# A change to a kernel

A Trainium2 kernel in Tile. Each change is traced through the code before it is run; then its result is given, and at the end why.

## The inputs

From the reference program:

~~~python
D_MODEL = 1024
BATCH = 1
SEQ = 2048
DEPTH = 1
DEC_BATCH = 8
DEC_SEQ = 1
PAST_LEN = 16384
PAGE_SIZE = 128
N_META = 16
POOL_WIDTH = D_MODEL // 2
POOL_WINDOWS = (2, 4, 8, 16)
POOL_GROUPS = len(POOL_WINDOWS)
POOL_GROUP_IN = POOL_WIDTH // POOL_GROUPS
POOL_GROUP_OUT = D_MODEL // POOL_GROUPS
POOL_HIST = max(POOL_WINDOWS) - 1
SSM_WIDTH = D_MODEL // 2
SSM_GROUP_CH = 16
SSM_GROUPS = SSM_WIDTH // SSM_GROUP_CH
SSM_STATE = 64
D_FF = 2816
CONV_W = 3
RMS_EPS = 1e-6
DT_MIN = 1e-3
DT_MAX = 1e-1
IN_COLS = POOL_WIDTH + SSM_WIDTH + 2 * D_MODEL
kernel_name = "hybrid_pool_s5_convffn_decode_step"
_first_inputs = setup_inputs
_narrow_inputs = setup_inputs
~~~

The reference program's inputs, by name, type and shape:

~~~text
x_prompt: float32 [1, 2048, 1024]
x_sample: float32 [8, 1, 1024]
state_pool: float32 [1, 8, 15, 512]
state_ssm_re: float32 [1, 8, 32, 64]
state_ssm_im: float32 [1, 8, 32, 64]
state_conv: float32 [1, 8, 2, 2816]
meta_tokens: float32 [16, 1024]
norm1_g: float32 [1, 1024]
w_in: float32 [1, 1024, 3072]
pool_w: float32 [1, 4, 128, 256]
pool_scale: float32 [1, 1024]
ssm_A_re: float32 [1, 32, 64]
ssm_A_im: float32 [1, 32, 64]
ssm_log_dt: float32 [1, 32]
ssm_B_re: float32 [1, 32, 64, 16]
ssm_B_im: float32 [1, 32, 64, 16]
ssm_C_re: float32 [1, 32, 16, 64]
ssm_C_im: float32 [1, 32, 16, 64]
ssm_D: float32 [1, 512]
w_glu: float32 [1, 512, 2048]
w_out: float32 [1, 1024, 1024]
norm2_g: float32 [1, 1024]
w_up: float32 [1, 1024, 5632]
conv_w: float32 [1, 3, 2816]
conv_b: float32 [1, 2816]
w_down: float32 [1, 2816, 1024]
norm_f_g: float32 [1024]
~~~

## The kernel

This version passes the check below. Parts that the changes do not touch are left out, as marked.

~~~python
import math
from contextlib import ExitStack
import concourse.bass as bass
import concourse.tile as tile
from concourse import mybir
from concourse.masks import make_identity
from concourse._compat import with_exitstack
F32 = mybir.dt.float32
F32R = mybir.dt.float32r
BF16 = mybir.dt.bfloat16
I32 = mybir.dt.int32
AF = mybir.ActivationFunctionType
ALU = mybir.AluOpType
MUL, ADD, SUB, MAX = ALU.mult, ALU.add, ALU.subtract, ALU.max
PSUM = bass.MemoryType.PSUM
DRAM = bass.MemoryType.DRAM
P = 128
D = 1024
KT = 8
DFF = 2816
NF = 22
NMETA = 16
NS = 8
EPS = 1e-6
G = 32
TC = 8
NCH = 258
UC = 16 + NCH
YC = 8 + NCH
MAGIC = 12582912.0
PIECES = [(0, 280), (280, 664), (664, 1048), (1048, 1432), (1432, 1816), (1816, 2072)]
PARTS = [(0, 1), (2, 3, 4, 5)]
SKIP = 14
NG = 2072 - SKIP
GP_PIECES = [(0, 266), (266, 650), (650, 1034), (1034, 1418), (1418, 1802), (1802, 2058)]
# ... lines 36 to 41 stand in the diff
    return math.ldexp(round(math.ldexp(m, n)), e - n)
INV2PI = 0.15915494309189535
C1 = _bits(INV2PI, 12)
C2 = _bits(INV2PI - C1, 12)
C3 = INV2PI - C1 - C2
LN2H = _bits(math.log(2.0), 12)
LN2L = math.log(2.0) - LN2H
@with_exitstack
def hybrid_kernel(ctx, tc, x_prompt, x_sample, state_pool, state_re, state_im, state_conv, meta,
                  norm1_g, w_in, pool_w, pool_scale, A_re, A_im, log_dt, B_re, B_im, C_re, C_im,
                  ssm_D, w_glu, w_out, norm2_g, w_up, conv_w, conv_b, w_down, norm_f_g,
                  y_p, y_s, pool_p, re_p, im_p, conv_p, pool_s, re_s, im_s, conv_s,
                  dbg=None, stop=None):
    nc = tc.nc
    V, S, T, GP = nc.vector, nc.scalar, nc.tensor, nc.gpsimd
    dma, gdma = nc.sync.dma_start, nc.gpsimd.dma_start
# ... lines 58 to 60 left out
    w_in, w_glu, w_out, w_up, w_down = w_in[0], w_glu[0], w_out[0], w_up[0], w_down[0]
    pool_w = pool_w[0]
    def pool(name, bufs=1, space=None, side=None):
        kw = dict(name=name, bufs=bufs)
        if space is not None:
            kw["space"] = space
        if side is not None:
            kw["side"] = side
        if space is not DRAM:
            kw["reuse_waits"] = "tile"
        return tc.tile_pool(**kw)
    const = ctx.enter_context(pool("const"))
    wctx = ctx.enter_context(ExitStack())
    wpool = wctx.enter_context(pool("wpool", side="right"))
    psum = ctx.enter_context(pool("psum", space=PSUM))
    dram = ctx.enter_context(pool("dram", space=DRAM))
    def bank(tag, name):
        return psum.tile([P, 512], F32, tag=tag, name=name, bufs=4)
    U1 = dram.tile([512, TC, UC], F32, name="U1")
    Y1 = dram.tile([512, TC, YC], F32, name="Y1")
    UP = dram.tile([512, 16 + 2064], F32, name="UP")
    PD = dram.tile([D, NG], F32, name="PD")
    GS = dram.tile([D, NG], F32, name="GS")
    TZ = dram.tile([G, P, P], F32, name="TZ")
# ... lines 85 to 91 stand in the diff
    colv = const.tile([P, 112], F32, name="colv")
    c_scale, c_cb, c_cw = 16, 24, 46
    warm = const.tile([P, 1], F32, name="warm")
    S.activation(warm, ident[:, 0:1], AF.Square)
    def col(i):
        return colv[:, i:i + 1]
    def split(raw, hi, lo, eng=None):
        S.copy(hi, raw)
        return (eng or V).tensor_tensor(lo, raw, hi.bitcast(F32), op=SUB)
    def load_w(srcs, name):
        raw = wpool.tile([P, 1024], F32, tag="raw", name=f"raw_{name}", bufs=2)
        hi = wpool.tile([P, 1024], F32R, tag="whi", name=f"whi_{name}", bufs=3)
        lo = wpool.tile([P, 1024], F32R, tag="wlo", name=f"wlo_{name}", bufs=3)
        n = 0
        for a, k, src in srcs:
            c = src.shape[-1]
            dst = raw[:, 0:k * (1024 // k)].rearrange("p (k c) -> p k c", k=k)[:, :, a:a + c]
            dma(dst, src)
        split(raw, hi, lo)
        return hi, lo
    def mm3(ps, wh, wl, xh, xl, start, stop):
        T.matmul(ps, wh, xh, start=start, stop=False)
        T.matmul(ps, wh, xl, start=False, stop=False)
        T.matmul(ps, wl, xh, start=False, stop=stop)
    def rest_parts(x, src, r):
        S.copy(x[:, :, 0:r], src)
        V.tensor_tensor(x[:, :, 32:32 + r], src, x[:, :, 0:r].bitcast(F32), op=SUB)
    def rest_products(ps, x, wh, wl, start, stop):
        if not stop:
            T.matmul(ps[0:64, :], x, wh, start=start, stop=False)
        T.matmul(ps[0:32, :], x[:, 0:32], wl, start=False, stop=False)
        if stop:
            T.matmul(ps[0:64, :], x, wh, start=False, stop=True)
    def rest_add(pl, x, ps, r, name):
        t = pl.tile([32, 512], F32, tag="rest", name=f"rest_{name}", bufs=1)[0:r]
        S.copy(t, ps[32:32 + r, :])
        V.tensor_tensor(x, ps[0:r, :], x, op=ADD)
        V.tensor_tensor(x, t, x, op=ADD)
    def rsqrt(pl, out, ss, n, name):
        v = pl.tile([P, 8], F32, tag="rs_v", name=f"rv_{name}", bufs=2)[:, :n]
        h = pl.tile([P, 8], F32, tag="rs_h", name=f"rh_{name}", bufs=2)[:, :n]
        t = pl.tile([P, 8], F32, tag="rs_t", name=f"rt_{name}", bufs=2)[:, :n]
        iy = pl.tile([P, 8], I32, tag="rs_i", name=f"ri_{name}", bufs=2)[:, :n]
        V.tensor_scalar(v, ss, 1.0 / D, EPS, op0=MUL, op1=ADD)
        V.tensor_scalar(h, v, -0.5, None, op0=MUL)
        V.tensor_scalar(iy, v.bitcast(I32), 1, None, op0=ALU.logical_shift_right)
# ... lines 138 to 143 left out
    def transpose_split(src, m, hi, lo, off, name):
        for q in range(2):
            ps = bank("B", f"ptr_{name}_{q}")
            v = ps.rearrange("p (k c) -> p k c", k=4)
            for k in range(4):
                kt = 4 * q + k
                T.transpose(v[:, k, 0:m], src[0:m, kt * P:(kt + 1) * P], ident[0:m, 0:m])
            dst = hi[:, 4 * q:4 * q + 4, off:off + m]
            S.copy(dst, v[:, :, 0:m])
            V.tensor_tensor(lo[:, 4 * q:4 * q + 4, off:off + m], v[:, :, 0:m], dst.bitcast(F32), op=SUB)
    gsc = ctx.enter_context(ExitStack())
    h1pool = gsc.enter_context(pool("h1pool"))
    evac = gsc.enter_context(pool("evac"))
    h0ctx = ExitStack()
    h0pool = h0ctx.enter_context(pool("h0pool"))
    hT = []
    for j, (a, b) in enumerate(PIECES):
        hp = h0pool if j in PARTS[0] else h1pool
        hT.append((hp.tile([P, KT, b - a], F32R, name=f"hTh{j}"), hp.tile([P, KT, b - a], F32R, name=f"hTl{j}")))
    usp = evac.tile([P, 4, NS], F32, name="usp")
    ssum = evac.tile([P, 4, NS], F32, name="ssum")
    psamp = evac.tile([16, 512], F32, name="psamp")
    xctx = ExitStack()
    xpool = xctx.enter_context(pool("xpool", side="right"))
    g1B = xpool.tile([P, D], F32, name="g1B")
    def norm_piece(j):
        a, b = PIECES[j]
        tiles = []
        off = 0
        if j == 0:
            tiles.append((0, 24, None))
            off = 24
        while off < b - a:
            tiles.append((off, P, a + off - 24))
            off += P
        ss = xpool.tile([P, 4], F32, tag="ss", name=f"ss_{j}", bufs=2)
        rs = xpool.tile([P, 4], F32, tag="rs", name=f"rs_{j}", bufs=2)
        xs = []
        if j == 0:
            V.memset(ss[:, 0:1], 1.0)
        for i, (o, m, p0) in enumerate(tiles):
            xt = xpool.tile([P, D], F32, tag="xt", name=f"xt_{j}_{i}", bufs=4)
            if p0 is None:
# ... lines 187 to 189 left out
            else:
                dma(xt, x_prompt[p0:p0 + P, :])
            junk = xpool.tile([P, D], BF16, tag="junk", name=f"junk_{j}_{i}", bufs=1)
            S.activation(junk[0:m], xt[0:m], AF.Square, accum_out=ss[0:m, i:i + 1])
            xs.append(xt)
        if j == 0:
            dma(g1B, norm1_g[0].partition_broadcast(P))
        rsqrt(xpool, rs[:, 0:len(tiles)], ss[:, 0:len(tiles)], len(tiles), f"n1_{j}")
        for i, (o, m, p0) in enumerate(tiles):
# ... lines 199 to 203 left out
    def proj(ps, w, j, skip=0):
        hi, lo = w
        xh, xl = hT[j]
# ... lines 207 to 212 left out
    def u_ssm(m, j, w):
# ... lines 214 to 228 left out
        else:
            nch = n // TC
            c0 = 16 + (a - 8) // TC
# ... lines 232 to 234 left out
    def u_pool(m, j, w):
# ... lines 236 to 240 left out
        rows = UP[m * P:(m + 1) * P, :]
# ... lines 242 to 262 left out
    vrow = xpool.tile([P, P], F32, tag="sr", name="vrow", bufs=2)
# ... lines 264 to 281 left out
    for r0 in range(0, 352, P):
        n = min(P, 352 - r0)
        sr = xpool.tile([P, P], F32, tag="sr", name=f"sr_{r0}", bufs=2)
# ... lines 285 to 308 left out
    def pool_d(g, j):
# ... lines 310 to 317 left out
        while step < w:
            nxt = gpool.tile([P, 400], F32, tag=f"s{step % 3}", name=f"s_{g}_{j}_{step}", bufs=1)
            lo = 2 * step - 1
# ... lines 321 to 335 left out
    def gate_pool(g, part):
        pr = gpool.tile([P, 256], F32, tag="pwr", name=f"pwr_{g}_{part}", bufs=1)
        ph = gpool.tile([P, 256], F32R, tag="pwh", name=f"pwh_{g}_{part}", bufs=2)
        pl = gpool.tile([P, 256], F32R, tag="pwl", name=f"pwl_{g}_{part}", bufs=2)
# ... lines 340 to 342 left out
        for j in PARTS[part]:
# ... lines 344 to 346 left out
            for i in range(2):
# ... lines 348 to 355 left out
                c0 = a + skip - SKIP
                nc.scalar.dma_start(PD[m * P:(m + 1) * P, c0:c0 + n], sg[:, 0:n])
                yield
    def gate_ssm(m, part):
        w = w_in_tile(16 + m, f"gs{part}_{m}")
        for j in PARTS[part]:
# ... lines 362 to 368 left out
            c0 = a + skip - SKIP
# ... lines 370 to 384 left out
    def ssm_setup():
# ... lines 386 to 395 left out
        for i, dst in enumerate((lr, li)):
# ... lines 397 to 415 left out
        dt, th, mg = t32("dt"), t32("th"), t32("mg")
        exp(dt, ld)
        V.tensor_tensor(th, li, dt, op=MUL)
        V.tensor_tensor(er, lr, dt, op=MUL)
# ... lines 420 to 422 left out
        R = tp.tile([P, G, 9], F32, name="R")
# ... lines 424 to 430 left out
        tl, A, s, ph, pl = t32("tl"), t32("A"), t32("s"), t32("ph"), t32("pl")
        V.tensor_copy(thr, th)
        tH = thr.bitcast(F32)
        V.tensor_tensor(tl, th, tH, op=SUB)
# ... lines 435 to 438 left out
        V.tensor_scalar(A, tH, C1, None, op0=MUL)
        frac(A, er)
        V.tensor_scalar(s, th, C3, None, op0=MUL)
        V.scalar_tensor_tensor(s, tl, C2, s, op0=MUL, op1=ADD)
        V.scalar_tensor_tensor(s, tH, C2, s, op0=MUL, op1=ADD)
        V.scalar_tensor_tensor(s, tl, C1, s, op0=MUL, op1=ADD)
        V.tensor_scalar(ph, A, 768.0, None, op0=ADD)
        V.tensor_scalar(ph, ph, 768.0, None, op0=SUB)
        V.tensor_tensor(A, A, ph, op=SUB)
        V.tensor_tensor(pl, A, s, op=ADD)
        ph8, pl8 = t32("ph8"), t32("pl8")
        V.tensor_scalar(ph8, ph, 8.0, None, op0=MUL)
        frac(ph8, er)
        V.tensor_scalar(pl8, pl, 8.0, None, op0=MUL)
# ... lines 453 to 489 left out
        V.tensor_tensor(den, lr, lr, op=MUL)
        V.tensor_tensor(t, li, li, op=MUL)
        V.tensor_tensor(den, den, t, op=ADD)
        V.reciprocal(den, den)
        V.tensor_scalar(nr, ar, 1.0, None, op0=SUB)
        V.tensor_tensor(qr, nr, lr, op=MUL)
        V.tensor_tensor(t, ai, li, op=MUL)
        V.tensor_tensor(qr, qr, t, op=ADD)
        V.tensor_tensor(qr, qr, den, op=MUL)
        V.tensor_tensor(qi, ai, lr, op=MUL)
        V.tensor_tensor(t, nr, li, op=MUL)
        V.tensor_tensor(qi, qi, t, op=SUB)
        V.tensor_tensor(qi, qi, den, op=MUL)
# ... lines 503 to 509 left out
        V.tensor_tensor(cr, cr, ct, op=SUB)
        V.tensor_tensor(ci, Y[:, :, 1:9], qrb, op=MUL)
        V.tensor_tensor(ct, X[:, :, 1:9], qib, op=MUL)
        V.tensor_tensor(ci, ci, ct, op=ADD)
# ... lines 514 to 523 left out
        for c in range(2):
            rows = slice(c * P, (c + 1) * P)
# ... lines 526 to 541 left out
        V.tensor_tensor(AH, AH, hs, op=ADD)
# ... lines 543 to 550 left out
        for _ in gate_ssm(m, 0):
            pass
    for g in range(4):
        for _ in gate_pool(g, 0):
# ... lines 555 to 557 left out
    BA = wk.tile([P, G, 16], F32, name="BA")
# ... lines 559 to 561 left out
    for dst, src in ((BA, B_re), (BB, B_im)):
        for i in range(2):
            dma(dst[i * 64:(i + 1) * 64], src[0].rearrange("g n p -> n g p"))
    for dst, src in ((CA, C_re), (CB, C_im)):
# ... lines 566 to 573 left out
    def wt(g, shape, tag, bufs=1):
        return wk.tile(shape, F32, tag=tag, name=f"{tag}_{g}", bufs=bufs)
# ... lines 576 to 579 left out
        GP.tensor_tensor(dst, dst, t, op=op)
# ... lines 581 to 619 left out
        V.tensor_tensor(cosT, c1, c2, op=MUL)
        V.tensor_tensor(tt, s1, s2, op=MUL)
        V.tensor_tensor(cosT, cosT, tt, op=SUB)
        tu = wt(g, [P, 17, 16], "tu")
        GP.tensor_tensor(sinT, s1, c2, op=MUL)
        GP.tensor_tensor(tu, c1, s2, op=MUL)
        GP.tensor_tensor(sinT, sinT, tu, op=ADD)
        h.update(u=u, tp=tp_, kc=kc, co=cosT.rearrange("p a b -> p (a b)")[:, 0:NCH], si=sinT.rearrange("p a b -> p (a b)")[:, 0:NCH])
    def ssm_states(g):
        h = held[g]
        u, co, si = h["u"], h.pop("co"), h.pop("si")
# ... lines 631 to 639 left out
        V.tensor_tensor(ga, pc, co, op=MUL)
        turned(gb, pc)
        V.tensor_tensor(ga, ga, gb, op=SUB)
# ... lines 643 to 653 left out
        py = bank("B", f"pyo_{g}")
# ... lines 655 to 687 left out
    for c in range(2):
        rows = slice(c * P, (c + 1) * P)
# ... lines 690 to 710 left out
    def z_piece(j):
# ... lines 712 to 715 left out
        c0 = 10 + (a + o - 10) // TC
# ... lines 717 to 736 left out
    def glu(i, w, js):
        wh, wl = w
        for j in js:
# ... lines 740 to 756 left out
            GP.tensor_tensor(m[:, 0:n], m[:, 0:n], gt[:, 0:n], op=MUL)
# ... lines 758 to 760 left out
    for i, _ in enumerate(units):
# ... lines 762 to 766 left out
    wo = octx.enter_context(pool("wo"))
    zs = zctx.enter_context(pool("zs", side="right"))
    zy = zctx.enter_context(pool("zy2", side="right"))
    wo_ = [[wo.tile([P, KT, 512], F32R, name=f"wo{n}0") for n in "hl"]]
    wo.tile([P, 64], F32, name="wo_gap")
    wo_.append([wo.tile([P, KT, 512], F32R, name=f"wo{n}1") for n in "hl"])
    def w_out_tile(i):
        raw = zs.tile([P, D], F32, tag="raw", name=f"wor_{i}", bufs=2)
        dma(raw, w_out[i * P:(i + 1) * P, :])
        for h in range(2):
            split(raw[:, 512 * h:512 * (h + 1)], wo_[h][0][:, i, :], wo_[h][1][:, i, :])
# ... lines 778 to 783 left out
    for i in range(2, KT):
        glu(i, glu_w(i), range(6))
        w_out_tile(i - 2)
    for i in range(6, KT):
# ... lines 788 to 791 left out
    upA = fctx.enter_context(pool("upA", side="right"))
    bctx = ExitStack()
    bpool = bctx.enter_context(pool("bpool", side="right"))
    nctx = ExitStack()
    ost = nctx.enter_context(pool("ost", side="right"))
    osc = nctx.enter_context(pool("osc", side="right"))
    pctx = ExitStack()
    osm = pctx.enter_context(pool("osm", side="right"))
    MGv = [t.rearrange("(k p) c -> p k c", p=P) for t in MG]
    H2v = H2.rearrange("(k p) c -> p k c", p=P)
    g2B = osc.tile([P, D], F32, name="g2B")
    begun, last_add = [], [None]
    me = osm.tile([P, KT, 64], F32R, name="me")
    V.memset(me.bitcast(F32), 0.0)
    def later(dst, src):
        with tc.issue_after(begun[0]):
            return dma(dst, src)
    def out_products(j):
        a, b = GP_PIECES[j]
        tiles = col_tiles(j)
        ss = osc.tile([P, 4], F32, tag="ss", name=f"oss_{j}", bufs=2)
        rs = osc.tile([P, 4], F32, tag="rs", name=f"ors_{j}", bufs=2)
        if j == 0:
            V.memset(ss[:, 0:1], 1.0)
        x2 = []
        for t, (o, r, p0) in enumerate(tiles):
            mt = osm.tile([P, KT, P], F32, tag="mt", name=f"mt_{j}_{t}", bufs=4)
            m = mt[:, :, 0:r]
            if p0 is None:
                begun.append(dma(m, MGv[j][:, :, o:o + r]).ins)
            else:
                later(m, MGv[j][:, :, o:o + r])
            if p0 is None:
                rest_parts(me, m, r)
            else:
                mh = osm.tile([P, KT, P], F32R, tag="mh", name=f"mh_{j}_{t}", bufs=2)
                ml = osm.tile([P, KT, P], F32R, tag="ml", name=f"ml_{j}_{t}", bufs=2)
                split(m, mh, ml)
            xt = osc.tile([P, D], F32, tag="x2", name=f"x2_{j}_{t}", bufs=4)
            if p0 is None:
                later(xt[0:8], x_sample)
                later(xt[8:10], meta[14:16, :])
            else:
                later(xt, x_prompt[p0:p0 + P, :])
            x2.append(xt)
            acc = [bank("A", f"po_{j}_{t}_{h}") for h in range(2)]
            if p0 is None:
                for h in range(2):
                    for k in range(KT):
                        rest_products(acc[h], me[:, k, :], wo_[h][0][:, k, :], wo_[h][1][:, k, :], k == 0, k == KT - 1)
                    rest_add(ost, xt[0:r, h * 512:(h + 1) * 512], acc[h], r, f"o{h}")
            else:
                for h in range(2):
                    for k in range(KT):
                        wH, wL = wo_[h][0][:, k, :], wo_[h][1][:, k, :]
                        T.matmul(acc[h], mh[:, k, :], wH, start=k == 0, stop=False)
                        T.matmul(acc[h], mh[:, k, :], wL, start=False, stop=False)
                        T.matmul(acc[h], ml[:, k, :], wH, start=False, stop=k == KT - 1)
                    c = slice(h * 512, (h + 1) * 512)
                    last_add[0] = V.tensor_tensor(xt[:, c], acc[h], xt[:, c], op=ADD)
            dma(X2D[a + o:a + o + r, :], xt[0:r])
            jk = osc.tile([P, D], BF16, tag="junk", name=f"ojk_{j}_{t}", bufs=1)
            S.activation(jk[0:r], xt[0:r], AF.Square, accum_out=ss[0:r, t:t + 1])
        return ss, rs, x2
    def out_norm(j, ss, rs, x2):
        a = GP_PIECES[j][0]
        tiles = col_tiles(j)
        if j == 0:
# ... lines 860 to 866 stand in the diff
            V.scalar_tensor_tensor(xs[0:r], x2[t][0:r], rs[0:r, t:t + 1], g2B[0:r], op0=MUL, op1=MUL)
            ht = ost.tile([P, KT, P], F32, tag="ht", name=f"ht_{j}_{t}", bufs=2)
            for q in range(2):
                ps = bank("B", f"pn2_{j}_{t}_{q}")
                v = ps.rearrange("p (k c) -> p k c", k=4)
# ... lines 872 to 880 stand in the diff
            return bpool.tile([P, 4, NH], F32, tag="B", name=f"{name}_{s}", bufs=5)
        b11, b21, b12, b22, t = bt("b11"), bt("b21"), bt("b12"), bt("b22"), bt("bt")
        for dst, k0, c in ((b11, 0, c0), (b12, 0, c0 + NH), (b22, 4, c0 + NH), (b21, 4, c0)):
            dma(dst, H2v[:, k0:k0 + 4, c:c + NH])
        ops = {}
        made = []
        def sp(key, src):
            i = SLOTS[(7 * s + len(ops)) % 8]
            x = (xe if i == 7 else xc).tile([P, 2, 4, NH], F32R, tag=f"x{i}", name=f"x{key}_{s}", bufs=1)
            split(src, x[:, 0], x[:, 1], GP if s == 0 and key in (2, 5) else V)
            ops[key] = (x[:, 0], x[:, 1])
        GP.tensor_tensor(t, b12, b11, op=SUB)
        GP.tensor_tensor(b12, b22, b12, op=SUB)
        def make(key):
            if key in ops:
                return ops[key]
            if key == 6:
                made.append(V.tensor_tensor(b11, b22, t, op=SUB))
            if key == 4:
                GP.tensor_tensor(b11, b21, b11, op=SUB)
            sp(key, {1: b11, 6: b11, 7: b12, 5: t, 3: b22, 4: b11, 2: b21}[key])
            return ops[key]
        make.made = made
        return make
    def w_ops(s, f):
        r1 = upA.tile([P, KT, P], F32, tag="r", name=f"wr1_{s}_{f}", bufs=4)
        r2 = upA.tile([P, KT, P], F32, tag="r", name=f"wr2_{s}_{f}", bufs=4)
        later(r1, w_up[:, f * P:(f + 1) * P].rearrange("(k p) c -> p k c", p=P))
        later(r2, w_up[:, DFF + f * P:DFF + (f + 1) * P].rearrange("(k p) c -> p k c", p=P))
        ops = {}
        def sp(key, src):
            hi = fw.tile([P, 4, P], F32R, tag="wh", name=f"wh{key}_{s}_{f}", bufs=9)
            lo = fw.tile([P, 4, P], F32R, tag="wl", name=f"wl{key}_{s}_{f}", bufs=9)
            split(src, hi, lo)
            ops[key] = (hi, lo)
        def st(name):
            return upA.tile([P, 4, P], F32, tag=name, name=f"w{name}_{s}_{f}", bufs=2)
        a11, a12, a21, a22 = r1[:, 0:4, :], r1[:, 4:8, :], r2[:, 0:4, :], r2[:, 4:8, :]
        s2, s3, s4 = st("S2"), st("S3"), st("S4")
        GP.tensor_tensor(s3, a11, a21, op=SUB)
        s1 = a21
        GP.tensor_tensor(s1, a21, a22, op=ADD)
        GP.tensor_tensor(s2, s1, a11, op=SUB)
        GP.tensor_tensor(s4, a12, s2, op=SUB)
        srcs = {1: a11, 6: s2, 7: s3, 5: s1, 3: s4, 4: a22, 2: a12}
        def make(key):
            if key not in ops:
                sp(key, srcs[key])
            return ops[key]
        return make
    def ft(tag, name, bufs=1):
        return fs.tile([P, NH], F32, tag=tag, name=name, bufs=bufs)
    def up(s, f, X, W):
        n = 2 * NH
        nm = f"{s}_{f}"
        pr = {}
        for key in ORDER:
            p_ = psum.tile([P, 512], F32, tag="AB"[key % 2], name=f"pu{key}_{nm}", bufs=4)
            for k in range(4):
                mm3(p_[:, 0:NH], W[key][0][:, k, :], W[key][1][:, k, :], X[key][0][:, k, :], X[key][1][:, k, :], k == 0, k == 3)
            pr[key] = p_[:, 0:NH]
        g = fs.tile([P, n + 2], F32, tag="g", name=f"g_{nm}", bufs=2)
        v = fs.tile([P, n], F32, tag="v", name=f"v_{nm}", bufs=2)
        off = 0 if s == 0 else 2
        if s:
            GP.tensor_copy(g[:, 0:2], hist[:, :, f])
        s1, s16, t, s5 = ft("s1", f"s1_{nm}"), ft("s16", f"s16_{nm}"), ft("t", f"t_{nm}"), ft("s5", f"s5_{nm}")
        S.copy(s1, pr[1])
        V.tensor_tensor(g[:, off:off + NH], pr[2], s1, op=ADD)
        V.tensor_tensor(s16, pr[6], s1, op=ADD)
        S.copy(s5, pr[5])
        V.tensor_tensor(s1, pr[5], s16, op=ADD)
        V.tensor_tensor(g[:, off + NH:off + n], pr[3], s1, op=ADD)
# ... lines 954 to 997 stand in the diff
    out_norm(4, *out_products(4))
    rest = out_products(5)
    octx.close()
    lctx = ExitStack()
    xc = lctx.enter_context(pool("xc"))
    with tc.high_priority(offset=120):
        for key in ORDER[:3]:
            mk(key)
    tc.add_manual_dep(last_add[0].ins, mk.made[0].ins.name,
                      mybir.DependencyInfo(mybir.DependencyClass.NoSync, mybir.DependencyReason.DATA),
                      reason="the next phase's first operands do not wait behind the last sum")
    pctx.close()
    fw = lctx.enter_context(pool("fw"))
    with tc.high_priority(offset=120):
        for key in ORDER[:3]:
            mw(key)
        mk(ORDER[3])
        mw(ORDER[3])
    out_norm(5, *rest)
# ... lines 1017 to 1022 stand in the diff
        X = {}
        for f in range(NF):
            if s or f:
                mw = w_ops(s, f)
            W = {}
            for key in ORDER:
                if f == 0:
                    X[key] = mk(key)
                W[key] = mw(key)
            if s == NSB - 1 and f == 0:
# ... lines 1033 to 1041 stand in the diff
        T.transpose(pq[0:88, 0:P], gsamp[:, 4 * q:4 * q + 4, :].rearrange("p b f -> p (b f)"), ident)
        so = ft("s1", f"so_{q}")
        V.tensor_copy(so[0:88, 0:P], pq[0:88, 0:P])
        for i in range(4):
            dma(conv_s[0, 4 * q + i, 1, :].rearrange("(f p) -> f p", p=P), so[i * NF:(i + 1) * NF, 0:P])
    pq = bank("B", "pgp")
    T.transpose(pq[0:44, 0:P], hist.rearrange("p k f -> p (k f)"), ident)
    so = ft("s1", "sop")
    V.tensor_copy(so[0:44, 0:P], pq[0:44, 0:P])
    dma(conv_p[0, 0].rearrange("k (f p) -> (k f) p", p=P), so[0:44, 0:P])
# ... lines 1052 to 1060 stand in the diff
        V.tensor_tensor(s0, s0, s1, op=ADD)
        rsqrt(ds_, rs[:, 0:n], s0, n, f"nf_{name}")
        for j, (x, r, dst) in enumerate(tiles):
            if scaled and j % 2:
                S.activation(x[0:r], x[0:r], AF.Copy, scale=rs[0:r, j:j + 1])
            elif scaled:
# ... lines 1067 to 1156 stand in the diff
        'norm1_g', 'w_in', 'pool_w', 'pool_scale', 'ssm_A_re', 'ssm_A_im', 'ssm_log_dt', 'ssm_B_re', 'ssm_B_im',
        'ssm_C_re', 'ssm_C_im', 'ssm_D', 'w_glu', 'w_out', 'norm2_g', 'w_up', 'conv_w', 'conv_b', 'w_down', 'norm_f_g']
_OUTS = [(1, 2048, 1024), (8, 1, 1024), (1, 1, 15, 512), (1, 1, 32, 64), (1, 1, 32, 64), (1, 1, 2, 2816),
         (1, 8, 15, 512), (1, 8, 32, 64), (1, 8, 32, 64), (1, 8, 2, 2816)]
def kernel(**inputs):
    import numpy as _np
    import concourse.bacc as _bacc
    import concourse.tile as _tile
    from concourse import mybir as _mybir
    from concourse.bass_utils import run_bass_kernel_spmd as _run
    nc = _bacc.Bacc("TRN2", target_bir_lowering=False, num_devices=1)
    arrays, args = {}, []
    for name in _INS:
        a = _np.ascontiguousarray(inputs[name])
        arrays[f"in_{name}_dram"] = a
        args.append(nc.dram_tensor(f"in_{name}_dram", a.shape, _mybir.dt.from_np(a.dtype), kind="ExternalInput").ap())
    for i, shape in enumerate(_OUTS):
        args.append(nc.dram_tensor(f"out_{i}_dram", shape, F32, kind="ExternalOutput").ap())
# ... lines 1175 to 1178 left out
~~~

## The check

Each version is built for the chip and then run in the instruction-level simulator with its race detector on. The run must end, and the outputs must be finite and agree with the reference within bounds. A version can fail by a data race, a semaphore race, a deadlock, NaN or inf, wrong values, a read of memory that it has not written, or a refusal by the build. The simulator fills memory that was never written with NaN and refuses most reads of bytes that still belong to an earlier tile. Tile gives a tile its slot at its first write; tiles of one tag take their slots in the order in which the code first writes them, while other ready work may be reordered; a deadlock over slots is found when the kernel is built.

## Change 1, to the kernel above

~~~diff
--- before.py
+++ after.py
@@ -36,6 +36,7 @@
 NH = 344
 NSB = 3
 NU = 2 * NH * NSB
+NT = 1024
 WIN = (2, 4, 8, 16)
 def _bits(x, n):
     m, e = math.frexp(x)
@@ -85,7 +86,7 @@
     MG = [dram.tile([D, b - a], F32, name=f"MG{j}") for j, (a, b) in enumerate(GP_PIECES)]
     X2D = dram.tile([NG, D], F32, name="X2D")
     H2 = dram.tile([D, NU], F32, name="H2")
-    AT = dram.tile([DFF, NU], F32, name="AT")
+    SD = [dram.tile([DFF // 2, n, NT], F32, name=f"SD{i}") for i, n in enumerate((2, 2, 3))]
     ident = const.tile([P, P], F32, name="ident")
     make_identity(nc, ident)
     stT = const.tile([P, NS, 2, NF], F32, name="stT")
@@ -860,7 +861,7 @@
             later(g2B, norm2_g[0].partition_broadcast(P))
             zpad = ost.tile([P, KT, NU - NG], F32, name="zpad")
             GP.memset(zpad, 0.0)
-            gdma(H2v[:, :, NG:NU], zpad)
+            gdma(H2v[:, :, 0:NU - NG], zpad)
         rsqrt(osc, rs[:, 0:len(tiles)], ss[:, 0:len(tiles)], len(tiles), f"n2_{j}")
         for t, (o, r, p0) in enumerate(tiles):
             xs = ost.tile([P, D], F32, tag="xs", name=f"xs_{j}_{t}", bufs=1)
@@ -872,9 +873,17 @@
                 for k in range(4):
                     T.transpose(v[:, k, 0:r], xs[0:r, (4 * q + k) * P:(4 * q + k + 1) * P], ident[0:r, 0:r])
                 S.copy(ht[:, 4 * q:4 * q + 4, 0:r], v[:, :, 0:r])
-            dma(H2v[:, :, a + o:a + o + r], ht[:, :, 0:r])
+            if p0 is None:
+                parts = ((0, NS, NH), (NS, r, 6))
+            else:
+                m = min(max(336 - p0, 0), r)
+                parts = ((0, m, p0 + 8), (m, r, p0 + m + 16))
+            for i0, i1, c in parts:
+                if i1 > i0:
+                    dma(H2v[:, :, c:c + i1 - i0], ht[:, :, i0:i1])
     hist = upA.tile([P, 2, NF], F32, name="hist")
     gsamp = upA.tile([P, NS, NF], F32, name="gsamp")
+    asamp = upA.tile([P, NF, NS], F32, name="asamp")
     def b_tiles(s):
         c0 = 2 * NH * s
         def bt(name):
@@ -954,44 +963,83 @@
         V.tensor_tensor(t, pr[7], s16, op=ADD)
         GP.tensor_tensor(v[:, NH:n], t, s5, op=ADD)
         V.tensor_tensor(v[:, 0:NH], pr[4], t, op=ADD)
-        if s < NSB - 1:
-            GP.tensor_copy(hist[:, :, f], g[:, off + n - 2:off + n])
+        GP.tensor_copy(hist[:, :, f], g[:, off + n - 2:off + n])
+        c = fs.tile([P, n], F32, tag="c", name=f"c_{nm}", bufs=2)
+        if s == 0:
+            S.copy(gsamp[:, :, f], g[:, NH:NH + 8])
+            GP.tensor_copy(g[:, NH + 6:NH + 8], g[:, NH - 2:NH])
+            def at(i):
+                return bass.AP(tensor=g.tensor, offset=g.offset + 6 + i, ap=[list(g.ap[0]), [NH, 2], [1, NH - 8]])
+            cv = c.rearrange("p (h c) -> p h c", h=2)[:, :, 8:]
         else:
-            GP.tensor_copy(hist[:, :, f], g[:, off + n - 8:off + n - 6])
-        o = 10 if s == 0 else 0
-        m = n - o
-        h0 = 8 if s == 0 else 0
-        c = fs.tile([P, n], F32, tag="c", name=f"c_{nm}", bufs=2)
-        S.activation(c[:, o:n], g[:, h0:h0 + m], AF.Identity, scale=col(c_cw + f), bias=col(c_cb + f))
-        V.scalar_tensor_tensor(c[:, o:n], g[:, h0 + 1:h0 + 1 + m], col(c_cw + NF + f), c[:, o:n], op0=MUL, op1=ADD)
-        V.scalar_tensor_tensor(c[:, o:n], g[:, h0 + 2:h0 + 2 + m], col(c_cw + 2 * NF + f), c[:, o:n], op0=MUL, op1=ADD)
+            def at(i):
+                return g[:, i:i + n]
+            cv = c
+        S.activation(cv, at(0), AF.Identity, scale=col(c_cw + f), bias=col(c_cb + f))
+        V.scalar_tensor_tensor(cv, at(1), col(c_cw + NF + f), cv, op0=MUL, op1=ADD)
+        V.scalar_tensor_tensor(cv, at(2), col(c_cw + 2 * NF + f), cv, op0=MUL, op1=ADD)
         if s == 0:
-            V.tensor_copy(gsamp[:, :, f], g[:, 0:8])
-            V.tensor_scalar(c[:, 0:8], stT[:, :, 0, f], col(c_cw + f), col(c_cb + f), op0=MUL, op1=ADD)
-            V.scalar_tensor_tensor(c[:, 0:8], stT[:, :, 1, f], col(c_cw + NF + f), c[:, 0:8], op0=MUL, op1=ADD)
-            V.scalar_tensor_tensor(c[:, 0:8], g[:, 0:8], col(c_cw + 2 * NF + f), c[:, 0:8], op0=MUL, op1=ADD)
-            V.memset(c[:, 8:10], 0.0)
+            cs = c[:, NH:NH + 8]
+            V.tensor_scalar(cs, stT[:, :, 0, f], col(c_cw + f), col(c_cb + f), op0=MUL, op1=ADD)
+            V.scalar_tensor_tensor(cs, stT[:, :, 1, f], col(c_cw + NF + f), cs, op0=MUL, op1=ADD)
+            V.scalar_tensor_tensor(cs, gsamp[:, :, f], col(c_cw + 2 * NF + f), cs, op0=MUL, op1=ADD)
+            V.memset(c[:, 0:8], 0.0)
         S.activation(c, c, AF.Gelu_apprx_tanh)
         GP.tensor_tensor(c, c, v, op=MUL)
-        GP.dma_start(AT[f * P:(f + 1) * P, 2 * NH * s:2 * NH * (s + 1)], c)
+        if s == 0:
+            GP.tensor_copy(asamp[:, f, :], c[:, NH:NH + 8])
+        inner.append(c)
+        if f % 2 == 0:
+            return
+        ce, co = inner
+        inner.clear()
+        o = 8 if s == 0 else 0
+        w = NH - o
+        q0 = s * NH - 8 if s else 0
+        rows = slice(f // 2 * P, (f // 2 + 1) * P)
+        def put(i, x):
+            GP.dma_start(SD[i][rows, :, q0:q0 + w], x[:, :, o:])
+        ce, co = [x.rearrange("p (h c) -> p h c", h=2) for x in (ce, co)]
+        e = fe.tile([P, 3, NH], F32, tag="e", name=f"e_{nm}", bufs=1)
+        put(1, co)
+        V.tensor_tensor(e[:, 0], ce[:, 1], co[:, 1], op=ADD)
+        V.tensor_tensor(e[:, 1], e[:, 0], ce[:, 0], op=SUB)
+        V.tensor_tensor(ce[:, 1], ce[:, 0], ce[:, 1], op=SUB)
+        V.tensor_tensor(e[:, 2], co[:, 0], e[:, 1], op=SUB)
+        put(0, ce)
+        put(2, e)
+    inner = []
     ORDER = (1, 2, 6, 5, 3, 7, 4)
     SLOTS = (0, 1, 2, 6, 3, 4, 5, 7)
     def sname(pl, tag, name):
         return pl.tile([P, 4, P], F32, tag=tag, name=name, bufs=2).rearrange("p a b -> p (a b)").bitcast(F32R)
-    def dw_tile(f, h, name):
-        raw = upA.tile([P, KT, P], F32, tag="r", name=f"dwr_{name}", bufs=4).rearrange("p (k a) b -> p k (a b)", k=2)
-        hi = dpre.tile([P, 2, 512], F32R, tag="hi", name=f"dwh_{name}", bufs=3)
-        lo = dpre.tile([P, 2, 512], F32R, tag="lo", name=f"dwl_{name}", bufs=3)
-        ins = dma(raw, w_down[f * P:(f + 2) * P, h * 512:(h + 1) * 512].rearrange("(k p) c -> p k c", p=P))
-        split(raw, hi, lo)
+    DPROD = {1: ((0, 0), ((0, 0),)), 2: ((1, 0), ((1, 0),)), 6: ((2, 1), ((1, 1), (0, 1), (0, 0))), 5: ((2, 0), ((0, 1), (0, 0))),
+             3: ((2, 2), ((1, 1),)), 7: ((0, 1), ((1, 1), (0, 1))), 4: ((1, 1), ((1, 1), (0, 1), (0, 0), (1, 0)))}
+    SIGNS = {6: (SUB, ADD), 5: (SUB,), 7: (SUB,), 4: (SUB, ADD, SUB)}
+    def t_tile(key, kp, hi, lo, pl=None):
+        raws = []
+        for n, (kr, h) in enumerate(DPROD[key][1]):
+            raw = (pl or dt).tile([P, 4, P] if pl else [P, 512], F32, tag="S3" if pl else "tr", name=f"tr_{key}_{kp}_{n}", bufs=2 if pl else 6)
+            if pl:
+                raw = raw.rearrange("p a b -> p (a b)")
+            f = 2 * kp + kr
+            dma(raw, w_down[f * P:(f + 1) * P, h * 512:(h + 1) * 512])
+            raws.append(raw)
+        for n, op in enumerate(SIGNS.get(key, ())):
+            GP.tensor_tensor(raws[0], raws[0], raws[n + 1], op=op)
+        split(raws[0], hi, lo)
+        return hi, lo
+    def s_tile(key, h, k0):
+        i, part = DPROD[key][0]
+        nm = f"{key}_{h}_{k0}"
+        m = min(2, NF // 2 - k0)
+        raw = upA.tile([P, KT, P], F32, tag="r", name=f"sr_{nm}", bufs=4).rearrange("p (k a) b -> p k (a b)", k=2)[:, 0:m]
+        hi = dpre.tile([P, 2, 512], F32R, tag="hi", name=f"sh_{nm}", bufs=3)[:, 0:m]
+        lo = dpre.tile([P, 2, 512], F32R, tag="lo", name=f"sl_{nm}", bufs=3)[:, 0:m]
+        ins = dma(raw, SD[i][k0 * P:(k0 + m) * P, part, h * 512:(h + 1) * 512].rearrange("(k p) c -> p k c", p=P)).ins
+        for k in range(m):
+            split(raw[:, k], hi[:, k], lo[:, k])
         return hi, lo, ins
-    def a_tiles(b, f, dst):
-        c0 = 10 + 512 * b
-        raw = upA.tile([P, KT, P], F32, tag="r", name=f"ar_{b}_{f}", bufs=4).rearrange("p (k a) b -> p k (a b)", k=2)
-        dma(raw, AT[f * P:(f + 2) * P, c0:c0 + 512].rearrange("(k p) c -> p k c", p=P))
-        for k in range(2):
-            split(raw[:, k, :], *dst[k])
-        return dst
     for j in range(4):
         out_norm(j, *out_products(j))
     mk, mw = b_tiles(0), w_ops(0, 0)
@@ -1017,6 +1065,7 @@
     nctx.close()
     fs = lctx.enter_context(pool("fs"))
     xe = lctx.enter_context(pool("xe"))
+    fe = lctx.enter_context(pool("fe"))
     for s in range(NSB):
         if s:
             mk = b_tiles(s)
@@ -1033,9 +1082,9 @@
                 bctx.close()
                 dpre = fctx.enter_context(pool("dpre", side="right"))
             if s == NSB - 1 and f == NF - 1:
-                w_first = dw_tile(0, 0, "0_0_0")
-                first = (sname(upA, "S2", "ah_0_0"), sname(upA, "S3", "al_0_0")), (sname(upA, "S4", "ah_0_1"), dpre.tile([P, 512], F32R, name="al_0_1"))
-                a_first = a_tiles(0, 0, first)
+                s_first = s_tile(1, 0, 0)
+                t_first = [t_tile(1, 0, sname(upA, "S2", "th_0"), sname(upA, "S4", "tl_0"), upA),
+                           t_tile(1, 1, sname(upA, "S2", "th_1"), sname(upA, "S4", "tl_1"), upA)]
             up(s, f, X, W)
     for q in range(2):
         pq = bank("B", f"pgs_{q}")
@@ -1052,9 +1101,32 @@
     lctx.close()
     dctx = ExitStack()
     ds_ = dctx.enter_context(pool("ds"))
-    da = dctx.enter_context(pool("da"))
+    dt = dctx.enter_context(pool("dt"))
     gfB = ds_.tile([P, D], F32, name="gfB")
-    dma(gfB, norm_f_g.partition_broadcast(P))
+    x1 = [ds_.tile([P, D], F32, name=f"x1_{q}") for q in range(8)]
+    x2 = [ds_.tile([P, D], F32, name=f"x2_{q}") for q in range(8)]
+    L, R = slice(0, 512), slice(512, D)
+    ss = [[[ds_.tile([P, 5], F32, name=f"dss_{r}_{h}_{c}") for c in range(2)] for h in range(2)] for r in range(2)]
+    for r in range(2):
+        for h in range(2):
+            for c in range(2):
+                V.memset(ss[r][h][c], 1.0)
+    def token_parts(r, q):
+        out = []
+        starts = (0, 336, 680, NT)
+        first = ((0, 672, 1360), (336, 1016, 1704))[r]
+        for s in range(NSB):
+            a, b = max(q * P, starts[s]), min((q + 1) * P, starts[s + 1])
+            if a < b:
+                out.append((a - q * P, b - q * P, first[s] + a - starts[s]))
+        return out
+    def residual(dst, r, q, c):
+        for a, b, p in token_parts(r, q):
+            dma(dst[a:b], X2D[10 + p:10 + p + b - a, c])
+    def half_sum(x, s):
+        jk = ds_.tile([P, 512], BF16, tag="junk", name="djk", bufs=1)
+        r = x.shape[0]
+        S.activation(jk[0:r], x, AF.Square, accum_out=s)
     def last_norm(tiles, s0, s1, name, scaled=False):
         n = len(tiles)
         rs = ds_.tile([P, 5], F32, tag="rs", name=f"drs_{name}", bufs=2)
@@ -1067,90 +1139,125 @@
                 V.tensor_scalar(x[0:r], x[0:r], rs[0:r, j:j + 1], None, op0=MUL)
             else:
                 V.scalar_tensor_tensor(x[0:r], x[0:r], rs[0:r, j:j + 1], gfB[0:r], op0=MUL, op1=MUL)
-            dma(dst, x[0:r])
-    def down(b, rest):
-        extra = None
-        c0 = 10 + 512 * b
-        last = b == 3
-        x2, x2_rows = [], []
-        at = []
-        for j in range(4):
-            x2.append(ds_.tile([P, D], F32, tag="x2", name=f"dx2_{b}_{j}", bufs=6))
-            x2_rows.append((X2D[c0 + P * j:c0 + P * (j + 1), :]))
-        tiles = [(x2[j], P, y_p[0, 512 * b + P * j:512 * b + P * (j + 1), :]) for j in range(4)]
-        if b == 1:
-            xe, se = rest
-            tiles.append((xe, NS, y_s.rearrange("b o d -> (b o) d")))
-        ss = [ds_.tile([P, 5], F32, tag=f"ss{h}", name=f"dss_{b}_{h}", bufs=2) for h in range(2)]
-        def half_sum(j, h, r):
-            jk = ds_.tile([P, 512], BF16, tag="junk", name=f"djk_{b}_{j}_{h}", bufs=1)
-            S.activation(jk[0:r], tiles[j][0][0:r, 512 * h:512 * (h + 1)], AF.Square, accum_out=ss[h][0:r, j:j + 1])
-        def add(j, h, acc):
-            c = slice(h * 512, (h + 1) * 512)
-            V.tensor_tensor(x2[j][:, c], acc, x2[j][:, c], op=ADD)
-            half_sum(j, h, P)
-        def products(acc, j, i, w, k2):
-            xh, xl = at[i][0][:, j * P:(j + 1) * P], at[i][1][:, j * P:(j + 1) * P]
-            T.matmul(acc, xh, w[0][:, k2, :], start=i == 0, stop=False)
-            T.matmul(acc, xh, w[1][:, k2, :], start=False, stop=False)
-            T.matmul(acc, xl, w[0][:, k2, :], start=False, stop=i == NF - 1)
+            for a, b, d in dst:
+                dma(d, x[a:b])
+    def outputs(r, q):
+        return [(a, b, y_p[0, p:p + b - a, :]) for a, b, p in token_parts(r, q)]
+    xs = ds_.tile([NS, D], F32, name="xsamp")
+    se = ds_.tile([P, NF, 64], F32R, name="se")
+    def samples_add(ae, cols, name):
+        t = ds_.tile([32, 512], F32, tag="rest", name=f"rest_{name}", bufs=1)[0:NS]
+        S.copy(t, ae[32:32 + NS, :])
+        V.tensor_tensor(t, ae[0:NS, :], t, op=ADD)
+        for c in cols:
+            V.tensor_tensor(xs[:, c], t, xs[:, c], op=ADD)
+    SAMPLES = {1: (0, (L, R)), 2: (1, (L,)), 5: (0, (R,)), 3: (1, (R,))}
+    DORDER = (1, 2, 6, 5, 3, 7, 4)
+    NP = NF // 2
+    tops = {}
+    def t_make(key, kp):
+        if (key, kp) not in tops:
+            tops[key, kp] = t_tile(key, kp, *[dt.tile([P, 512], F32R, tag=f"t{n}", name=f"t{n}_{key}_{kp}", bufs=14) for n in "hl"])
+    def finish(key, h, j, acc):
+        q = 4 * h + j
+        a, b = x1[q], x2[q]
+        if key == 1:
+            S.copy(b[:, L], acc)
+            V.tensor_tensor(a[:, L], acc, a[:, L], op=ADD)
+        elif key == 2:
+            V.tensor_tensor(a[:, L], acc, a[:, L], op=ADD)
+            half_sum(a[:, L], ss[0][h][0][:, j:j + 1])
+        elif key == 6:
+            V.tensor_tensor(b[:, L], acc, b[:, L], op=ADD)
+            GP.tensor_tensor(a[:, R], a[:, R], b[:, L], op=ADD)
+        elif key == 5:
+            V.tensor_tensor(a[:, R], acc, a[:, R], op=ADD)
+            V.tensor_tensor(b[:, R], acc, b[:, R], op=ADD)
+        elif key == 3:
+            V.tensor_tensor(a[:, R], acc, a[:, R], op=ADD)
+            half_sum(a[:, R], ss[0][h][1][:, j:j + 1])
+        elif key == 7:
+            V.tensor_tensor(b[:, L], acc, b[:, L], op=ADD)
+            GP.tensor_tensor(b[:, R], b[:, R], b[:, L], op=ADD)
+            half_sum(b[:, R], ss[1][h][1][:, j:j + 1])
+            xr = ds_.tile([P, 512], F32, tag="xr", name=f"xr_{q}", bufs=2)
+            residual(xr, 1, q, L)
+            GP.tensor_tensor(b[:, L], b[:, L], xr, op=ADD)
+            if h == 1:
+                GP.tensor_tensor(b[:, R], b[:, R], gfB[:, R], op=MUL)
+        else:
+            V.tensor_tensor(b[:, L], b[:, L], acc, op=SUB)
+            half_sum(b[:, L], ss[1][h][0][:, j:j + 1])
+            if h == 1:
+                GP.tensor_tensor(b[:, L], b[:, L], gfB[:, L], op=MUL)
+    for k in range(2):
+        tops[1, k] = t_first[k]
+    for n, key in enumerate(DORDER):
         for h in range(2):
-            V.memset(ss[h], 1.0)
-            acc = [bank("AB"[h], f"pd_{b}_{h}_{j}") for j in range(4)]
-            ws = []
-            for f in range(0, NF, 2):
-                begun = (b, h, f) == (0, 0, 0)
-                w = w_first if begun else dw_tile(f, h, f"{b}_{h}_{f}")
-                if begun:
-                    at += a_first
-                elif h == 0:
-                    at += a_tiles(b, f, [[da.tile([P, 512], F32R, tag=f"a{n}", name=f"a{n}_{b}_{f + k}", bufs=24) for n in "hl"] for k in range(2)])
-                if last and h == 1 and f >= NF - 4:
-                    ws.append((f, w))
-                    continue
-                for k2 in range(2):
-                    for j in range(4):
-                        products(acc[j], j, f + k2, w, k2)
-                if h == 0 and f == 8:
-                    with tc.issue_after(w[2].ins):
+            acc = [bank("AB"[h], f"pd_{key}_{h}_{j}") for j in range(4)]
+            last = (key, h) == (DORDER[-1], 1)
+            ae = bank("B", f"pde_{key}") if h == 0 and key in SAMPLES else None
+            ops = []
+            for k0 in range(0, NP, 2):
+                ks = range(k0, min(k0 + 2, NP))
+                if h == 0:
+                    for k in ks:
+                        t_make(key, k)
+                elif n + 1 < len(DORDER) and k0 % 4 == 0:
+                    t_make(DORDER[n + 1], k0 // 2)
+                    t_make(DORDER[n + 1], k0 // 2 + 1)
+                sh, sl, ins = s_first if (key, h, k0) == (1, 0, 0) else s_tile(key, h, k0)
+                for k in ks:
+                    ops.append((k, sh[:, k - k0], sl[:, k - k0]))
+                def products(j, k, xh, xl):
+                    c = slice(j * P, (j + 1) * P)
+                    th, tl = tops[key, k]
+                    T.matmul(acc[j], xh[:, c], th, start=k == 0, stop=False)
+                    T.matmul(acc[j], xh[:, c], tl, start=False, stop=False)
+                    T.matmul(acc[j], xl[:, c], th, start=False, stop=k == NP - 1)
+                if not (last and k0 >= NP - 3):
+                    for o in ops:
                         for j in range(4):
-                            dma(x2[j], x2_rows[j])
-                if b == 0 and h == 1 and f == 8:
-                    xe = ds_.tile([NS, D], F32, name="xe")
-                    sr = ds_.tile([P, NF, NS], F32, name="sraw")
-                    se = ds_.tile([P, NF, 64], F32R, name="se")
-                    with tc.issue_after(w[2].ins):
-                        dma(xe, X2D[0:NS, :])
-                        dma(sr, AT[:, 0:NS].rearrange("(f p) c -> p f c", p=P))
-                    V.memset(se.bitcast(F32), 0.0)
-                    rest_parts(se, sr, NS)
-                    extra = (xe, se)
-                if b == 1:
-                    if f == 0:
-                        ae = bank("BA"[h], f"pde_{h}")
-                    for k2 in range(2):
-                        rest_products(ae, se[:, f + k2, :], w[0][:, k2, :], w[1][:, k2, :], f + k2 == 0, f + k2 == NF - 1)
+                            products(j, *o)
+                        if ae is not None:
+                            f = 2 * o[0] + SAMPLES[key][0]
+                            rest_products(ae, se[:, f, :], *tops[key, o[0]], o[0] == 0, o[0] == NP - 1)
+                    ops = []
+                if (key, h) == (1, 0):
+                    if k0 == 0:
+                        V.memset(se.bitcast(F32), 0.0)
+                        rest_parts(se, asamp, NS)
+                    with tc.issue_after(ins):
+                        if k0 in (4, 6):
+                            for q in range(2 * k0 - 8, 2 * k0 - 4):
+                                residual(x1[q], 0, q, slice(0, D))
+                        if k0 == 6:
+                            dma(xs, X2D[0:NS, :])
+                        if k0 == 8:
+                            dma(gfB, norm_f_g.partition_broadcast(P))
+                if (key, h) == (2, 0) and k0 in (4, 6, 8, 10):
+                    with tc.issue_after(ins):
+                        for q in range(k0 - 4, k0 - 2):
+                            residual(x2[q][:, R], 1, q, R)
             for j in range(4):
-                for f, w in ws:
-                    for k2 in range(2):
-                        products(acc[j], j, f + k2, w, k2)
-                add(j, h, acc[j])
-                if last:
-                    c = slice(h * 512, (h + 1) * 512)
-                    GP.tensor_tensor(x2[j][:, c], x2[j][:, c], gfB[:, c], op=MUL)
-            if last and h == 1:
-                for j in (0, 2):
-                    last_norm(tiles[j:j + 2], ss[0][:, j:j + 2], ss[1][:, j:j + 2], f"{b}_{j}", scaled=True)
-            if b == 1:
-                rest_add(ds_, xe[:, h * 512:(h + 1) * 512], ae, NS, f"d{h}")
-                half_sum(4, h, NS)
-        if not last:
-            n = len(tiles)
-            last_norm(tiles, ss[0][:, 0:n], ss[1][:, 0:n], f"{b}")
-        return extra
-    rest = None
-    for b in range(4):
-        rest = down(b, rest)
+                for o in ops:
+                    products(j, *o)
+                finish(key, h, j, acc[j])
+            if ae is not None:
+                samples_add(ae, SAMPLES[key][1], f"{key}")
+            if key == 3:
+                tiles = [(x1[4 * h + j], P, outputs(0, 4 * h + j)) for j in range(4)]
+                if h == 0:
+                    for c, cols in enumerate((L, R)):
+                        half_sum(xs[:, cols], ss[0][0][c][0:NS, 4:5])
+                    tiles.append((xs, NS, [(0, NS, y_s.rearrange("b o d -> (b o) d"))]))
+                m = len(tiles)
+                last_norm(tiles, ss[0][h][0][:, 0:m], ss[0][h][1][:, 0:m], f"0_{h}")
+            if key == 4:
+                tiles = [(x2[4 * h + j], P, outputs(1, 4 * h + j)) for j in range(4)]
+                for j in range(0, 4, 4 - 2 * h):
+                    e = slice(j, j + 4 - 2 * h)
+                    last_norm(tiles[e], ss[1][h][0][:, e], ss[1][h][1][:, e], f"1_{h}_{j}", scaled=h == 1)
     dctx.close()
     fctx.close()
 _INS = ['x_prompt', 'x_sample', 'state_pool', 'state_ssm_re', 'state_ssm_im', 'state_conv', 'meta_tokens',
~~~

### Trace

1. Hunks in order.
- `NT = 1024`: a new constant.
- `AT` becomes three DRAM tiles `SD`, of shapes [1408, 2, 1024], [1408, 2, 1024] and [1408, 3, 1024].
- `out_norm`: zero pad moves to H2 columns 0:6; each `ht` store is split by `parts`.
- `upA` gains `asamp` [P, 22, 8].
- `up`: new column layout of `g` and `c`, a hand-built AP `at(i)`, pair buffer `inner`, tile `e` in a new pool `fe`, and `SD` stores.
- `dw_tile`/`a_tiles` become `t_tile`/`s_tile`, with `DPROD` and `SIGNS`.
- The prefetch before the last `up` uses `upA` tags r, S2, S3, S4.
- The down phase is rewritten: pool `da` becomes `dt`; `ds` gains `x1`, `x2`, eight `dss`, `xsamp`, `se`, `xr`; PSUM tags A/B are used for `acc` and `ae`.

2. H2 columns. Tile 0 (p0 None, r=10): samples to 344..351, meta rows to 6, 7. For p0=0, m=128, columns 8..135. For p0=256, m=80: tokens 256..335 to 264..343, then c = 256+80+16 = 352. For p0=1920, m=0: columns 1936..2063. With zeros at 0..5, all 2064 columns are written once, and `b_tiles` reads only these.

3. `up`, s=0. `at(i)` has offset 6+i and steps [344,2],[1,336]. Half 0, tap 0 starts at meta column 6 and tap 2 at column 8, token 0. Half 1 starts at 350, where `GP.tensor_copy(g[:, NH + 6:NH + 8], g[:, NH - 2:NH])` has put tokens 334 and 335; its last element is 350+2+335 = 687, inside 688. `gsamp` is copied before that overwrite, and the later step stays along the partition, as the Trainium skill's SBUF page requires. `hist` takes tokens 670, 671; at s=2 it takes 2046, 2047, which `conv_p` wants.

4. Is every byte of `c` set before Gelu? `cv` covers 8..343 and 352..687, `cs` covers 344..351, and the memset covers 0..7. Yes.

5. Pairing. f=0 appends and returns; f=1 unpacks both. Tag "c" has 2 slots; f=2's `c` needs the slot of f=0's or f=1's `c`, whose last readers already stand in the code. No circular wait. Stores: s=0 at q0=0, w=336; s=1 at 336, w=344; s=2 at 680, w=344, ending at 1024. Rows end at 11*128 = 1408.

6. Algebra. `e[:,0]` = A21+A22 = S1, `e[:,1]` = S1−A11 = S2, `ce[:,1]` = A11−A21 = S3, `e[:,2]` = A12−S2 = S4. T for key 6 is B22−B12+B11, key 5 is B12−B11, key 7 is B22−B12, key 4 is B22−B12+B11−B21. In `finish`: aL = P1+P2; bL = P1+P6; aR gains bL, P5 and P3; bR gains P5 and P1+P6+P7; bL gains P7 and the residual, and loses P4. All four blocks are the Winograd sums. Sample terms: B11 into L and R, B21 into L, B12−B11 into R, B22 into R. These are right as well.

7. Slots of `t0..t1` tags (14 each). Key 2: eleven tiles. At h=1, k0=0 two of the next key make 13; at k0=4 two more need tiles whose last reads stood at k0=0 and 2. No deadlock. The last group defers k0=8 and 10 (k=8, 9, 10) and finishes them per j.

8. PSUM. Four `acc` in A for h=0 plus `ae` in B; `ae` is consumed by `samples_add` before the next key's `ae`. For key 1, h=1, four B banks follow the release of `ae`. In `finish` each VectorE instruction has one PSUM input (`acc`), and GpSimd sees SBUF only.

9. Who writes `se` before its first read? In loop order at key=1, h=0, k0=0: `ae` exists because `key in SAMPLES`; the condition `if not (last and ...)` holds; `rest_products(ae, se[:, f, :], ...)` is traced with f=0, then f=2. Only afterwards comes `V.memset(se.bitcast(F32), 0.0)` and `rest_parts(se, asamp, NS)`. `se` is a fresh tile from `ds_`, with no earlier writer. So four matmuls read `se` columns 0 and 2 before any write; program order makes the memset the later access. Were the program to run, it would read unwritten bytes or those of a closed pool's tile.

10. Does the down phase fit? The removed `da` and the new residents are both large, so bytes per partition are added, rounded up to 32.
- `ds`: gfB 4096; x1 and x2 16*4096 = 65536; xsamp 4096; xr 2*2048 = 4096; se 22*64*4 = 5632; rest 2048; junk 1024; dss 8*32 = 256; rs 64; rsqrt tags 8*32 = 256. Sum 87104.
- `dt`: tr 6*2048 = 12288; th and tl 14*2*2048 = 57344. Sum 69632.
- `upA`: r 4*4096 = 16384; S2, S3, S4 6*2048 = 12288; hist 192; gsamp 704; asamp 704. Sum 30272.
- `dpre`: hi and lo 6*4096 = 24576.
- `const`, printed tiles only: ident 512, stT 1408, colv 448, warm 32. Sum 2400.
Total 87104+69632+30272+24576+2400 = 213984.

11. The Trainium skill's SBUF page gives 224 KiB active less 16 KiB of descriptor scratch: 229376−16384 = 212992. The total exceeds it by 992 bytes. Are the pools open together? `upA` and `dpre` close at `fctx.close()`, after `dctx.close()`; `const` belongs to `ctx`. Yes. Unseen `const` tiles could only add. The page says "≈208", so a margin of under 1 KiB is not beyond doubt.

12. Cross-check on the `up` loop: x tags 8*11008 = 88064; bpool 5*5504 = 27520; fw 36864; fs 5568+11008+5504 = 22080; fe 4128; upA 30272; const 2400. Total 211328, below 212992. That phase fits with `e` added, so of these two the down phase alone is over. Before the change it held da 98304, ds 42624, upA 29568, dpre 26624 and const 2400: 199520, which fitted.

13. Weighing. Two faults stand. The space overrun in the down phase falls when the build places pools, before any instruction is simulated. The read of `se` ahead of its memset holds on every schedule and would be met next; should the allocator's limit prove slightly above 208 KiB, that read of unwritten memory becomes the first failure. The forecast is a refusal by the build for lack of SBUF space.

Verdict before the run: the build refuses it (chance of passing: 3 in 100).

### Result

The version was refused by the build.

~~~text
ValueError: Not enough space for pool "dt" with 68 kb per partition, max_allocated=0 in MemoryType.SB. There was 66.875 kb per partition left
  Pool allocated at kernel.py:1104
  line 1283, in kernel: hybrid_kernel(tc, *args)
~~~

## Trying a fix

Steps 10 and 11 found the space fault: "dt" wants 68 KiB, the 69632 bytes of step 10, and 66.875 is left, so 1152 bytes are missing rather than 992. One `tr` slot is 2048 bytes. Step 9's late `se` write is mended too.

~~~diff
--- before.py
+++ after.py
@@ -1020,5 +1020,5 @@
         raws = []
         for n, (kr, h) in enumerate(DPROD[key][1]):
-            raw = (pl or dt).tile([P, 4, P] if pl else [P, 512], F32, tag="S3" if pl else "tr", name=f"tr_{key}_{kp}_{n}", bufs=2 if pl else 6)
+            raw = (pl or dt).tile([P, 4, P] if pl else [P, 512], F32, tag="S3" if pl else "tr", name=f"tr_{key}_{kp}_{n}", bufs=2 if pl else 5)
             if pl:
                 raw = raw.rearrange("p a b -> p (a b)")
@@ -1146,4 +1146,6 @@
     xs = ds_.tile([NS, D], F32, name="xsamp")
     se = ds_.tile([P, NF, 64], F32R, name="se")
+    V.memset(se.bitcast(F32), 0.0)
+    rest_parts(se, asamp, NS)
     def samples_add(ae, cols, name):
         t = ds_.tile([32, 512], F32, tag="rest", name=f"rest_{name}", bufs=1)[0:NS]
@@ -1225,7 +1227,4 @@
                     ops = []
                 if (key, h) == (1, 0):
-                    if k0 == 0:
-                        V.memset(se.bitcast(F32), 0.0)
-                        rest_parts(se, asamp, NS)
                     with tc.issue_after(ins):
                         if k0 in (4, 6):
~~~

Five `tr` slots make "dt" 66 KiB, under the 66.875 left, and key 4 needs only four raws at once, so each slot wait points to earlier work. `se` is now written before every `rest_products` that reads it, from `asamp`, complete since s=0. The build stopped before any simulation, so a wrong value or a race in the new products may still show; steps 2 to 6 make that unlikely. Chance of passing: 85 in 100.

The patched version passed the check.

The pass confirms that `dt` now fits, so the patch cures the fault; it was not run on a chip. The price is one of six `tr` slots, hence one raw row block fewer in flight. The moved `se` fill adds no order beyond a write before its reads. No run tested that hunk alone, and the unpatched order was never simulated, so step 9 stays a reading of the code.

## Why change 1 failed

All SBUF pools open at one moment share the partition's bytes, and a tag costs its slot count times its slot size even when fewer slots are in use. Tiles on left-out lines count too. Before the change, by step 12, the same phase held 199520 bytes: `da` was larger than `dt`, but `ds` had six `x2` slots where it now holds sixteen `x1` and `x2` tiles. For `se` the rule is write before read in program order: the old kernel filled it at `b == 0` and read it at `b == 1`.

On a chip. The build refuses this version, so no program exists and nothing reaches a chip.

The trace in hindsight. The forecast of a refusal for lack of SBUF space was right. Steps 10 and 11 decided it: the sum for `dt` is exact, while the excess of 992 bytes counted only printed tiles and fell 160 bytes short; what holds those 160 bytes is not printed. Step 11's doubt about the limit is settled: the pool does not fit.

Step 7 is false in "at k0=4 two more need tiles whose last reads stood at k0=0 and 2": 13 + 2 = 15 against 14 slots, so only one of the two needs the slot of a tile of key 2, that of k=0, last read at k0=0; the other takes a slot that no tile of key 2 holds. The tags it calls t0..t1 are `th` and `tl`. Step 1 lists `se` among what `ds` gains, though the removed `down` already took `se` from `ds_`.

Step 9 reads the order of the code rightly, but no run met that fault: the build stopped first, and the patched version fills `se` before the products.

To carry over. When a change makes tiles resident or sizes a new pool's `bufs`, add up every pool open at that moment in bytes per partition, both sides of SBUF included, and leave room for tiles that are not visible.
